# A change to a kernel

A Trainium2 kernel in raw Bass. Each change is traced through the code before it is run; then its result is given, and at the end why.

## The inputs

From the reference program:

~~~python
D_MODEL = 1024
BATCH = 1
SEQ = 128
DEPTH = 2
DEC_BATCH = 1
DEC_SEQ = 512
PAST_LEN = 128
GRID_W = 64
N_MIXERS = 2
N_DA = (DEPTH + 1) // 2
N_ML = DEPTH // 2
DA_HEADS = 8
DA_DK = 64
DA_DV = 2 * DA_DK
DA_QK = DA_HEADS * 2 * DA_DK
DA_V = DA_HEADS * DA_DV
ML_HEADS = 4
ML_DK = D_MODEL // 2 // ML_HEADS
ML_DV = D_MODEL // ML_HEADS
ML_QK = ML_HEADS * ML_DK
ML_V = ML_HEADS * ML_DV
ML_GATES = 2 * 2 * ML_HEADS
ML_IN = 2 * ML_QK + 2 * ML_V + ML_GATES
ML_CHUNK = 64
CONV_W = 3
D_FF = 2816
Q_BLOCK = 128
ROPE_THETA = 10000.0
ALPHA = (2 * DEPTH) ** 0.25
BETA = (8 * DEPTH) ** -0.25
EPS = 1e-5
kernel_name = 'hybrid_diffattn_mlstm_dit_step'
~~~

The reference program's inputs, by name, type and shape:

~~~text
x_prompt: float32 [1, 128, 1024]
x_sample: float32 [1, 512, 1024]
c: float32 [1, 1024]
cache_k: float32 [1, 1, 128, 8, 2, 64]
cache_v: float32 [1, 1, 128, 8, 128]
state_C: float32 [1, 1, 2, 4, 128, 256]
state_n: float32 [1, 1, 2, 4, 128]
state_m: float32 [1, 1, 2, 4]
c_ctx: float32 [1024]
ada_w: float32 [2, 1024, 6144]
ada_b: float32 [2, 6144]
ln_g: float32 [2, 2, 1024]
ln_b: float32 [2, 2, 1024]
da_w_qkv: float32 [1, 1024, 3072]
da_lam: float32 [1, 4, 64]
da_subln: float32 [1, 128]
da_w_o: float32 [1, 1024, 1024]
ml_w_in: float32 [1, 1024, 3088]
ml_conv_w: float32 [1, 3, 1024]
ml_conv_b: float32 [1, 1024]
ml_b_gate: float32 [1, 16]
ml_norm_w: float32 [1, 4, 256]
ml_w_out: float32 [1, 1024, 1024]
ffn_w_up: float32 [2, 1024, 5632]
ffn_conv_w: float32 [2, 3, 5632]
ffn_conv_b: float32 [2, 5632]
ffn_w_down: float32 [2, 2816, 1024]
~~~

## The kernel

This version passes the check below. Parts that the changes do not touch are left out, as marked.

~~~python
import math
from contextlib import ExitStack
import numpy as np
import concourse.bass as bass
from concourse import mybir
F32 = mybir.dt.float32
F32R = mybir.dt.float32r
ALU = mybir.AluOpType
ACT = mybir.ActivationFunctionType
AX = mybir.AxisListType
P = 128
D = 1024
KT = D // P
CTX, LAT = 128, 512
PAST = 128
C0, L0 = 1, CTX + 2
TP = 644
HALF = TP // 2
DFF = 2816
GH = DFF // P // 2
WMAX = GH * P
DA_HEADS, DK = 8, 64
ML_HEADS, MDK, MDV = 4, 128, 256
# ... lines 24 to 29 left out
KSCALE = MDK ** -0.5
NMOD = 6 * KT
AS = KT
NA = DEPTH * NMOD // AS
BUILD = 3
V_ADAB = 0
V_LNG = V_ADAB + DEPTH * NMOD
V_LNB = V_LNG + DEPTH * 2 * KT
V_FCW = V_LNB + DEPTH * 2 * KT
V_FCB = V_FCW + DEPTH * 2 * 3 * 2 * GH
V_MCW = V_FCB + DEPTH * 2 * 2 * GH
V_MCB = V_MCW + 3 * KT
V_SUB = V_MCB + KT
# ... lines 43 to 50 stand in the diff
U_WO = U_QKV + 3 * DA_HEADS
U_FFN0 = U_WO + KT
U_MLIN = U_FFN0 + 2 * (2 * GH + KT)
U_MLOUT = U_MLIN + 6 * ML_HEADS
U_FFN1 = U_MLOUT + KT
U_END = U_FFN1 + 2 * (2 * GH + KT)
# ... lines 57 to 60 left out
PIECES = ((0, 0, L0 - 1, 0, 0), (0, L0 - 1, HALF, L0 - 1, 1), (1, 0, HALF, HALF, 1))
SPANS = ((C0, C0 + CTX, 0), (L0, L0 + LAT, 1))
def _turn_uses():
    order = [("q", 0), ("k", 0)]
# ... lines 65 to 76 left out
    return {u: n for n, u in enumerate(order)}
USE = _turn_uses()
QT = (4, 0, 1, 2, 3)
GROWS = 100
GR = 36
G_MAX, G_E0, G_MIN, G_WS = 0, 5, 10, 15
def _ml_uses():
    order = []
    for h in range(ML_HEADS):
# ... lines 86 to 96 left out
        order += [("n", h), ("t", 5 * h + 2), ("t", 5 * h + 3)]
    order += [("t", 5 * ML_HEADS - 1), ("c", ML_HEADS - 1), ("s", ML_HEADS - 1)]
    return {u: n for n, u in enumerate(order)}
MUSE = _ml_uses()
def _ml_unit(what, h):
    if what in "qk":
# ... lines 103 to 108 stand in the diff
        def sb(name, shape, dt=F32, scope=ctx):
            return scope.enter_context(nc.sbuf_tensor(name, shape, dt))
        def ps(name, shape, scope=ctx):
            return scope.enter_context(nc.psum_tensor(name, shape, F32))
        def sem(name):
            return ctx.enter_context(nc.semaphore(name))
# ... lines 115 to 120 left out
        vec = sb("vec", [P, NV])
        ident = sb("ident", [P, P])
# ... lines 123 to 130 left out
        nst = sb("nst", [P, 2, ML_HEADS])
# ... lines 132 to 134 left out
        rs = sb("rs", [P, 2, HALF])
# ... lines 136 to 173 left out
        with ExitStack() as s:
            O32m = sb("O32m", [P, KT, TP], F32, s)
# ... lines 176 to 189 left out
            vc = sb("vc", [P, MDV + 2], F32, s)
            kw = sb("kw", [P, 2, P], F32, s)
            c0 = sb("c0", [P, 2, MDV], F32, s)
            cst = c0
            ab = sb("ab", [P, 2, 3 * P], F32, s)
            am = sb("am", [P, 2, 5 * P], F32, s)
# ... lines 196 to 205 stand in the diff
            sig = sb("sig", [P, 2, TP], F32, s)
            gr = [O32m[0:GR, k, :] for k in range(6)]
        pj = [ps(f"pj{k}", [P, 2, 512]) for k in range(1)]
        with ExitStack() as s:
            pj.append(ps("pj1", [P, 2, 512], s))
            st_mu = ps("st_mu", [P, 2, 512], s)
# ... lines 212 to 220 left out
        with ExitStack() as s:
            mS = ps("mS", [P, 2, 512], s)
# ... lines 223 to 227 left out
        w_hi, w_lo = sem("w_hi"), sem("w_lo")
# ... lines 229 to 248 left out
        t_full, t_free = sem("t_full"), sem("t_free")
        at_hi = sem("at_hi")
        roped, qk_hi, qk_ready, v_hi = (sem(n) for n in ("roped", "qk_hi", "qk_ready", "v_hi"))
        kv_out = [sem("k_out"), sem("v_out")]
        ck_split, sc_part = sem("ck_split"), sem("sc_part")
# ... lines 254 to 264 stand in the diff
        block = ctx.enter_context(nc.Block())
        def U(v):
            return v // 2, v % 2
        def loop(eng, n, body):
            with eng.Fori(0, n) as i:
                body(i)
        @block.sync
        def _(sp):
            sp.dma_start(vec[:, :], a["vecs"]).then_inc(vec_in, 16)
            sp.dma_start(ident[:, :], a["mats"][:, 0]).then_inc(const_in, 16)
            def load(src, pair, k, width, first=False):
                if not first:
                    sp.wait_ge(w_lo, 2 * pair + k - 1)
                sp.dma_start(wraw[k][:, 0:width], src).then_inc(w_landed[k], 16)
            def load_mod():
                w = a["w_ada"]
                for u in range(AS):
                    sp.dma_start(awr[u][:, :, :].rearrange("p a n -> p (a n)"), w[u]).then_inc(aw_landed[u], 16)
                sp.dma_start(X[:, :, :], a["xT"]).then_inc(xin, 16)
                def body(i):
                    for k in range(AS):
                        sp.wait_ge(aw_lo, AS * i + k + 1)
                        sp.dma_start(awr[k][:, :, :].rearrange("p a n -> p (a n)"), w[bass.ds(AS * i + AS + k, 1)].rearrange(
                            "a p n -> p (a n)")).then_inc(aw_landed[k], 16)
                loop(sp, NA - 1, body)
            def load_run(w, base, n, width, at=0):
                def body(i):
                    for k in range(2):
                        load(w[bass.ds(2 * i + k + at, 1)].rearrange("a p n -> p (a n)"), base // 2 + i, k, width)
                loop(sp, n // 2, body)
            load_mod()
            sp.dma_start(perm[:, :], a["mats"][:, 1]).then_inc(perm_in, 16)
            sp.dma_start(rope[:, :, :], a["rope"]).then_inc(rope_in, 16)
            for k in range(2):
                load(a["w_qkv"][k], 0, k, D, first=True)
            load_run(a["w_qkv"], 2, 3 * DA_HEADS - 2, D, at=2)
            load_run(a["w_wo"], U_WO, KT, D)
            def load_ffn(layer, base):
                for half in range(2):
                    b = base + half * (2 * GH + KT)
                    load_run(a["w_up"], b, 2 * GH, D, at=(2 * layer + half) * 2 * GH)
# ... lines 306 to 313 stand in the diff
            sp.dma_start(o["state_n"], nst[:, :, :].rearrange("p d h -> p (d h)")).then_inc(out_done, 16)
            for d in range(2):
                sp.dma_start(o["state_m"][4 * d:4 * d + 4].rearrange("(a c) -> a c", c=1), mst[32 * d:32 * d + 4, :]).then_inc(out_done, 16)
            for j in range(KT):
                sp.wait_ge(y_ready, j + 1)
                sp.dma_start(o["yT"][:, j], X[:, j, :]).then_inc(out_done, 16)
            sp.wait_ge(out_done, 16 * (KT + 3))
            for w in range(2):
                sp.wait_ge(kv_out[w], 16 * DA_HEADS)
            sp.wait_ge(c_out, 32 * ML_HEADS)
        @block.gpsimd
        def _(pool):
            nc.gpsimd.memset(ones[:, :], 1.0)
            nc.gpsimd.memset(mean_w[:, :], 1.0 / D).then_inc(ones_ready, 1)
            def split_run(base, n, width):
                def body(i):
                    for k in range(2):
                        pool.wait_ge(w_hi, base + 2 * i + k + 1)
                        nc.gpsimd.tensor_tensor(wlo[k][:, 0:width], wraw[k][:, 0:width],
                                                whi[k][:, 0:width].bitcast(F32), ALU.subtract).then_inc(w_lo, 1)
                loop(pool, n // 2, body)
            def split_ffn(base, n, first):
                b = base + 2 * GH + KT
                for j in range(KT):
                    split_one(base + first + j, D)
                    residual(j)
                split_run(base + first + KT, 2 * GH - first - KT, D)
                split_run(base + 2 * GH, KT, WMAX)
                split_run(b, 2 * GH, D)
                out_split(b + 2 * GH, n, WMAX, 0)
            def output_lo(src, h_inst):
                def body(j):
                    pool.wait_ge(h_hi, KT * h_inst + j + 1)
                    lo, x, hi = (t[:, bass.ds(j, 1), :].rearrange("p a t -> p (a t)") for t in (Hl, src, Hh))
                    nc.gpsimd.tensor_tensor(lo, x, hi.bitcast(F32), ALU.subtract).then_inc(o_ready, 1)
                loop(pool, KT, body)
            def out_split(base, n, width, first):
                for i in range(first, KT):
                    k = i % 2
                    pool.wait_ge(w_hi, base + i + 1)
                    nc.gpsimd.tensor_tensor(wlo[k][:, 0:width], wraw[k][:, 0:width],
                                            whi[k][:, 0:width].bitcast(F32), ALU.subtract).then_inc(w_lo, 1)
# ... lines 356 to 368 left out
            def h_lo(inst):
                for j in range(KT):
                    pool.wait_ge(h_hi, KT * inst + j + 1)
                    nc.gpsimd.tensor_tensor(Hl[:, j, :], h32[j % 2][:, :], Hh[:, j, :].bitcast(F32), ALU.subtract).then_inc(h_ready, 1)
# ... lines 373 to 375 left out
            def split_one(v, width):
                pool.wait_ge(w_hi, v + 1)
                nc.gpsimd.tensor_tensor(wlo[v % 2][:, 0:width], wraw[v % 2][:, 0:width],
                                        whi[v % 2][:, 0:width].bitcast(F32), ALU.subtract).then_inc(w_lo, 1)
            split_run(U_QKV, 3 * DA_HEADS + 2, D)
            output_lo(O32, 1)
            out_split(U_WO, 0, D, 2)
            split_run(U_FFN0, 2, D)
            h_lo(2)
            split_ffn(U_FFN0, 1, 2)
            split_run(U_MLIN, 2, D)
            h_lo(3)
            for j in range(KT):
                split_one(U_MLIN + 2 + j, D)
                residual(j)
            split_run(U_MLIN + 2 + KT, 6 * ML_HEADS - KT, D)
            output_lo(O32m, 4)
            out_split(U_MLOUT, 2, D, 2)
            split_run(U_FFN1, 2, D)
# ... lines 395 to 397 left out
        def _(pe):
            mm = nc.tensor.matmul
            def tile(pair, k, ks, n_k=KT, src=None, pairs=1, read=None):
# ... lines 401 to 409 left out
                for j in ks:
                    wh, wl = whi[k][:, j * P:(j + 1) * P], wlo[k][:, j * P:(j + 1) * P]
                    for n, (w, x) in enumerate(((wh, hi), (wh, lo), (wl, hi))):
# ... lines 413 to 423 left out
            def modulation():
                pe.wait_ge(cond_ready, 1)
                def turn_rows(n, slot):
                    pe.wait_ge(row_copied, n + 1)
                    for q in range(4):
                        at = 4 * n + q
# ... lines 430 to 665 left out
            def rows(h, d):
                pe.wait_ge(a_ready, 1)
                m_wait(("a", 2 * h + d))
                r = slice(32 * d, 32 * d + ML_HEADS)
                pick_h = ident[r, 32 * d + h:32 * d + h + 1].to_broadcast([ML_HEADS, P])
                mm(flatT[:, 0:LAT], pick_h, Ar[r, L0:L0 + LAT], start=True, stop=True)
                mm(flatT[:, LAT:LAT + P], pick_h, Ar[r, C0:C0 + CTX], start=True, stop=True).then_inc(mt_full, 1)
            def gate_tables():
                pe.wait_ge(gx_ready, 1)
                m_wait(("g", 0))
                for q, t in enumerate((3, 4, 5)):
                    for i in range(5):
                        c = L0 + i * P if i < 4 else C0
                        at = 64 * (5 * q + i)
                        nc.tensor.transpose(flatT[:, at:at + GR], gr[t][:, c:c + P], ident[0:GR, 0:GR])
                nc.tensor.transpose(flatT[:, 64 * G_WS:64 * G_WS + GR], gr[1][:, C0:C0 + CTX], ident[0:GR, 0:GR]).then_inc(mt_full, 1)
# ... lines 682 to 699 left out
            def m_turn_v(h, w):
                pe.wait_ge(pj_copied, MCOP + _ml_unit(f"v{w}", h) + 1)
# ... lines 702 to 706 left out
            def m_turn_k(h):
                m_wait(("k", h))
                nc.tensor.transpose(flatT[:, 0:P], h32[1][:, C0:C0 + CTX], ident[:, :]).then_inc(mt_full, 1)
# ... lines 710 to 822 left out
            pe.wait_ge(wg_ready, 1)
            pe.wait_ge(pj_added, 2 + 3 * KT)
            for j in range(KT):
                pe.wait_ge(h_ready, KT * 2 + j + 1)
                g_last = gates(j)
                if j == KT - 1:
                    g_last.then_inc(g_done, 1)
# ... lines 830 to 838 left out
        def _(act):
            fn = nc.scalar.activation
            def split(pair, k, width=D, guard=True):
# ... lines 842 to 844 left out
                nc.scalar.copy(whi[k][:, 0:width], wraw[k][:, 0:width]).then_inc(w_hi, 1)
# ... lines 846 to 859 left out
            def square(n, j):
# ... lines 861 to 863 left out
                fn(sqj[j % 2][:, :], X[:, j, :], ACT.Square).then_inc(sq_ready, 1)
            def layer_norm(n):
                nc.scalar.preload_act_table_set("natural_log_exp_and_others")
                act.wait_ge(mu_done, n + 1)
                fn(rs[:, :, :], st_mu[:, :, 0:HALF], ACT.Square).then_inc(musq_ready, 1)
# ... lines 869 to 871 left out
                fn(rs[:, :, :], rs[:, :, :], ACT.Exp, scale=-0.5).then_inc(rstd_ready, 1)
                act.drain()
                nc.scalar.copy(st_va[:, :, 0:HALF], rs[:, :, :]).then_inc(rstd_psum, 1)
# ... lines 875 to 889 left out
            def ffn(layer, base, last=False):
                for half in range(2):
                    b = base + half * (2 * GH + KT)
                    cnt = (2 * layer + half) * GH
                    def body(i, width=D):
# ... lines 895 to 901 left out
                        fn(fsg[:, :], fcv[0][:, :], ACT.Silu).then_inc(silu_ready, 1)
                        act.wait_ge(prod_ready, cnt + i + 1)
                        g = Gh[:, bass.ds(i, 1), :].rearrange("p a t -> p (a t)") if not isinstance(i, int) else Gh[:, i, :]
                        nc.scalar.copy(g, fpr[:, :]).then_inc(g_hi, 1)
# ... lines 906 to 917 left out
            nc.scalar.copy(condr[:, :, 0:2], cond[:, :, :]).then_inc(cond_hi, 1)
            def modulation(i, build=False):
                for k in range(AS):
# ... lines 921 to 923 left out
                    nc.scalar.copy(ahi[k % 4][:, :, :], awr[k][:, :, :]).then_inc(aw_hi, 1)
                    if build and k == 1:
                        x, hh = (t[:, bass.ds(i - BUILD, 1), :].rearrange("p a t -> p (a t)") for t in (X, Hh))
                        act.wait_ge(h_ready, i - BUILD)
                        for t0, t1, m in SPANS:
                            fn(h32[0][:, t0:t1], x[:, t0:t1], ACT.Identity, scale=la[:, bass.ds(i - BUILD, 1), m],
                               bias=lb[:, bass.ds(i - BUILD, 1), m])
                        act.drain()
                        nc.scalar.copy(hh, h32[0][:, :]).then_inc(h_hi, 1)
                    if build and k == 4:
                        fn(x, x, ACT.Copy, scale=ALPHA).then_inc(x_scaled, 1)
# ... lines 935 to 954 left out
            def turned(h, st):
                act.wait_ge(t_full, USE["t", 5 * h + st] + 1)
                if st == 0:
                    nc.scalar.copy(Aph[:, :], psT[:, 0, 0:CTX]).then_inc(at_hi, 1)
# ... lines 959 to 978 left out
            def q_hi(n):
                act.wait_ge(roped, 2 * n + 1)
                nc.scalar.copy(Qh[n % 2][:, :], h32[0][:, :]).then_inc(qk_hi, 1)
            def cache_hi(n):
                act.wait_ge(ckv_in, 32 * (n + 1))
                nc.scalar.copy(Kh[n % 2][:, L0 + LAT:KW], ckv[:, 0, :])
                nc.scalar.copy(Vh[n % 2][:, 4, :], ckv[:, 1, :]).then_inc(ckc_hi, 1)
            def k_hi(n):
                act.wait_ge(roped, 2 * n + 2)
                nc.scalar.copy(Kh[n % 2][:, 0:L0 + LAT], h32[1][:, 0:L0 + LAT]).then_inc(qk_hi, 1)
            def values_hi(h):
                act.wait_ge(t_full, USE["v", h] + 1)
                t = psT[:, :, :].rearrange("p a b -> p (a b)")[:, 0:5 * P].rearrange("p (c q) -> p c q", c=5)
                nc.scalar.copy(Vh[h % 2][:, 0:4, :], t[:, 0:4, :])
                nc.scalar.copy(Vh[h % 2][:, 5, :], t[:, 4, :]).then_inc(v_hi, 1)
            def output_hi(src, done, tiles, per=1):
                for j in tiles:
                    act.wait_ge(done, j // per + 1)
                    nc.scalar.copy(Hh[:, j, :], src[:, j, :]).then_inc(h_hi, 1)
            def o_out(h, span, w):
                act.wait_ge(o_full, 2 * h + w + 1)
                nc.scalar.copy(O32[:, h, span[0]:span[1]], psO[:, 0:span[1] - span[0]]).then_inc(o_free, 1)
            def o_square(h):
                act.drain()
                fn(ss[:, :], O32[:, h, :], ACT.Square).then_inc(osq_ready, 1)
            def rms(h):
                act.wait_ge(t_full, USE["r", h] + 1)
                fn(rs[:, :, :], psT[:, :, 0:HALF], ACT.Ln, scale=1.0 / P, bias=EPS).then_inc(t_free, 1)
                act.drain()
                fn(rs[:, :, :], rs[:, :, :], ACT.Exp, scale=-0.5).then_inc(rms_ready, 1)
# ... lines 1009 to 1055 left out
            fn(lam[:, 2:4], lam[:, 0:2], ACT.Exp).then_inc(lam_exp, 1)
# ... lines 1057 to 1071 left out
            o_out(DA_HEADS - 1, (L0, L0 + LAT), 1)
            o_square(DA_HEADS - 1)
            rms(DA_HEADS - 1)
            output_hi(O32, onorm, (KT - 1,))
            acc_tiles(U_WO, 0, D, D)
            layer_norm(0)
# ... lines 1078 to 1089 stand in the diff
            def mevac(what, h, dst):
                v = U_MLIN + _ml_unit(what, h)
                evac(v // 2, v % 2, dst)
                v += 2
                split(v // 2, v % 2)
            def m_exps(h, st):
# ... lines 1096 to 1101 left out
                for d in range(2):
                    bias = gq[:, G_MAX + i, d, h:h + 1]
                    at = 0 if i == 4 else i * P
                    if i < 4 and d == 0 and i > 0:
                        fn(mW[:, 0, 0:i * P], ab[:, 0, 0:i * P], ACT.Exp, bias=bias)
                    if i < 4 and d == 1 and i < 3:
                        fn(mW[:, 1, (i + 1) * P:LAT], ab[:, 1, i * P:3 * P], ACT.Exp, bias=bias)
                    last = fn(mW[:, d, at:at + P], am[:, d, i * P:(i + 1) * P], ACT.Exp, bias=bias)
                last.then_inc(me_ready, 1)
            def m_ab(h, d):
                act.wait_ge(mt_full, MUSE["a", 2 * h + d] + 1)
                nc.scalar.copy(ab[:, d, :], flat[:, d * P:d * P + 3 * P]).then_inc(ab_ready, 1)
            def m_turned(h, st):
                i = QT[st]
                act.wait_ge(mt_full, MUSE["t", 5 * h + st] + 1)
                if i == 4:
                    nc.scalar.copy(mAph[:, :], flat[:, 0:P]).then_inc(mat_hi, 1)
                else:
                    c = (i % 2) * P
                    nc.scalar.copy(mAh[:, :, c:c + P], flat[:, 0:6 * P].rearrange("p (c q) -> p c q", c=6)).then_inc(mat_hi, 1)
            def m_out(h, part):
# ... lines 1123 to 1125 left out
                at, w = (C0, P) if part == 0 else (L0 + (part - 1) * 2 * P, 2 * P)
                nc.scalar.copy(hO[:, :, at:at + w], mO[:, :, 0:w]).then_inc(mo_free, 1)
            def m_silu(h, w):
                act.wait_ge(mconv, 2 * h + w + 1)
                fn(h32[w][:, :], h32[w][:, :], ACT.Silu).then_inc(msilu, 1)
            def m_q_hi(h):
# ... lines 1132 to 1134 left out
                nc.scalar.copy(mQh[:, :], h32[0][:, :]).then_inc(mq_hi, 1)
            def m_k_hi(h):
                n0 = vec[:, V_N0:V_N0 + 2 * ML_HEADS].rearrange("p (d h) -> p d h", d=2)[:, :, h]
                act.wait_ge(msilu, 2 * h + 2)
                nc.scalar.copy(mKh[:, 0:TP - 2], h32[1][:, 0:TP - 2])
                nc.scalar.copy(mKh[:, TP - 2 + P:TP + P], n0).then_inc(mq_hi, 1)
            def m_v_hi(h, w):
                act.wait_ge(mt_full, MUSE["v", 2 * h + w] + 1)
                t = flat[:, 0:5 * P].rearrange("p (c q) -> p c q", c=5)
                nc.scalar.copy(vc[:, w * P:(w + 1) * P], t[:, 4, :])
                nc.scalar.copy(mVh[:, :, w * P:(w + 1) * P], t).then_inc(mv_hi, 1)
            def m_load_c(h):
                act.dma_start(c0[:, :, :], a["state_C"][:, h]).then_inc(c0_in, 16)
            def m_c_hi(h):
                act.wait_ge(c0_in, 16 * (h + 1))
                nc.scalar.copy(mCh[:, :, :], c0[:, :, :]).then_inc(mc_hi, 1)
            def m_states(h):
                act.wait_ge(mt_full, MUSE["n", h] + 1)
                act.wait_ge(c0_split, h + 1)
                nc.scalar.copy(nst[:, :, h:h + 1], mT[:, :, MDV:MDV + 1])
                nc.scalar.copy(cst[:, :, :], mT[:, :, 0:MDV]).then_inc(mt_free, 1)
# ... lines 1156 to 1158 left out
            def m_squares(h):
                act.wait_ge(mt_free, MUSE["c", h] + 1)
                fn(ss[:, :], hO[:, 0, :], ACT.Square)
                fn(rs[:, :, :].rearrange("p a b -> p (a b)"), hO[:, 1, :], ACT.Square).then_inc(msq_ready, 1)
            def m_rstd(h):
                act.wait_ge(mt_full, MUSE["s", h] + 1)
                fn(rs[:, :, :], mT[:, :, 0:HALF], ACT.Ln, scale=1.0 / MDV, bias=EPS).then_inc(mt_free, 1)
                act.drain()
                fn(rs[:, :, :], rs[:, :, :], ACT.Exp, scale=-0.5).then_inc(mrstd, 1)
            def m_sigmoid(t):
                act.drain()
                fn(t, t, ACT.Sigmoid).then_inc(sig_ready, 1)
                table()
            def m_head(h):
                prev, last = h > 0, h + 1 == ML_HEADS
# ... lines 1174 to 1179 left out
                if prev:
                    m_ab(h, 0)
                    act.wait_ge(mk_ready, h + 1)
                    mevac("v0", h, h32[0][:, :])
# ... lines 1184 to 1188 left out
                    mevac("v1", h, h32[1][:, :])
                    m_out(h - 1, 2)
                    m_sigmoid(sig[:, :, :])
                else:
                    act.wait_ge(mk_ready, h + 1)
                    mevac("v0", h, h32[0][:, :])
# ... lines 1195 to 1199 left out
                    mevac("v1", h, h32[1][:, :])
# ... lines 1201 to 1218 left out
                if last:
                    m_sigmoid(h32t[:, :, :])
                    act.wait_ge(tile_done, U_MLOUT)
                    output_hi(O32m, mout_done, range(0, 2), per=2)
                    m_out(h, 1)
                    output_hi(O32m, mout_done, range(2, 6), per=2)
# ... lines 1225 to 1229 left out
                else:
# ... lines 1231 to 1234 left out
                    m_q_hi(h + 1)
                    m_turned(h, 3)
                    m_k_hi(h + 1)
                    mevac("o0", h, sig[:, 0, :])
                    act.wait_ge(c_out, 32 * (h + 1))
                    m_load_c(h + 1)
# ... lines 1241 to 1247 stand in the diff
                fn(gr[1][:, C0:C0 + CTX], Ar[0:GR, C0:C0 + CTX], ACT.Exp, bias=gnb[0:GR, :]).then_inc(gx_ready, 1)
            mevac("q", 0, sx[:, 1:TP + 1])
            act.wait_ge(ax_ready, 1)
            fn(gr[2], gr[2], ACT.Exp, scale=-1.0)
            act.drain()
            fn(gr[2], gr[2], ACT.Ln, bias=1.0).then_inc(ln_ready, 1)
# ... lines 1254 to 1261 left out
            for h in range(ML_HEADS):
                m_head(h)
            output_hi(O32m, mout_done, range(6, 8), per=2)
            act.wait_ge(c_out, 32 * ML_HEADS)
            acc_tiles(U_MLOUT, 2, D, D)
# ... lines 1267 to 1270 left out
            for j in range(KT):
                act.wait_ge(xn_ready, KT * 3 + j + 1)
                fn(X[:, j, :], X[:, j, :], ACT.Identity, scale=xa[:, j:j + 1], bias=xb[:, j:j + 1]).then_inc(y_ready, 1)
        @block.vector
        def _(dve):
            tt, ts, stt = nc.vector.tensor_tensor, nc.vector.tensor_scalar, nc.vector.scalar_tensor_tensor
            def col(i, n=1):
                return vec[:, bass.ds(i, n)] if not isinstance(i, int) else vec[:, i:i + n]
            def add_bias(pm, t0, t1):
                b = vec[:, V_ADAB + t0:V_ADAB + t1]
# ... lines 1281 to 1287 left out
            def modulation(i, build=False):
                for k in range(AS):
                    dve.wait_ge(aw_hi, AS * i + k + 1)
                    tt(alo[k % 4][:, :, :], awr[k][:, :, :], ahi[k % 4][:, :, :].bitcast(F32), ALU.subtract).then_inc(aw_lo, 1)
                    if k == 3:
                        if not isinstance(i, int) or i > 0:
                            copy_rows(2 * i - 1, 1)
                        if build:
                            hl, hh = (h[:, bass.ds(i - BUILD, 1), :].rearrange("p a t -> p (a t)") for h in (Hl, Hh))
                            dve.wait_ge(h_hi, i - (BUILD - 1))
                            tt(hl, h32[0][:, :], hh.bitcast(F32), ALU.subtract).then_inc(h_ready, 1)
                copy_rows(2 * i, 0)
            def mod(layer, which):
                at = layer * NMOD + which * KT
                return mods[:, at:at + KT, :]
            def coefficients(ln, shift=None, scale=None):
                at = (2 * ln[0] + ln[1]) * KT
                g, b = vec[:, V_LNG + at:V_LNG + at + KT], vec[:, V_LNB + at:V_LNB + at + KT]
                if shift is None:
                    ts(xa[:, :], g, 1.0, None, ALU.mult)
                    ts(xb[:, :], b, 1.0, None, ALU.mult)
                    dve.drain()
                    return
                ts(xa[:, :], g, ALPHA, None, ALU.mult)
                ts(xb[:, :], b, ALPHA, None, ALU.mult)
                ts(la[:, :, :], scale, 1.0, None, ALU.add)
# ... lines 1314 to 1323 left out
            def gated(base, gate, acc):
# ... lines 1325 to 1329 left out
                def tile(j, k):
                    dve.wait_ge(tile_done, base + j + 1)
                    for bank, c0, c1, at, m in PIECES:
                        x = X[:, bass.ds(j, 1), at:at + c1 - c0].rearrange("p a t -> p (a t)")
                        gt = mods[:, bass.ds(gate + j, 1), m]
                        last = stt(out=x, in0=pj[k][:, bank, c0:c1], scalar=gt, in1=x, op0=ALU.mult, op1=ALU.add)
# ... lines 1336 to 1349 left out
            def layer_norm(n):
# ... lines 1351 to 1355 left out
                ts(sx[:, 0:TP], sx[:, 0:TP], 0.0, EPS, ALU.max, ALU.add).then_inc(var_ready, 1)
# ... lines 1357 to 1359 left out
                for j in range(KT):
# ... lines 1361 to 1363 left out
                    tt(x, x, st_mu[:, :, 0:HALF], ALU.subtract).then_inc(xn_ready, 1)
            def ffn(layer, base):
# ... lines 1366 to 1369 left out
                for half in range(2):
# ... lines 1371 to 1375 left out
                    def body(i):
# ... lines 1377 to 1392 left out
                        tt(gl, fpr[:, :], gh.bitcast(F32), ALU.subtract).then_inc(g_ready, 1)
# ... lines 1394 to 1407 left out
            tt(condr[:, :, 2:4], cond[:, :, :], condr[:, :, 0:2].bitcast(F32), ALU.subtract).then_inc(cond_ready, 1)
# ... lines 1409 to 1415 left out
            ts(lb[:, :, :], mod(0, 0), 1.0, None, ALU.mult).then_inc(coef_ready, 1)
# ... lines 1417 to 1433 left out
            def nmax(h, st):
# ... lines 1435 to 1439 left out
                ts(sm[:, 2:4], sm[:, 0:2], -QSCALE, None, ALU.mult).then_inc(nmax_ready, 1)
            def combine(h, st):
# ... lines 1442 to 1448 left out
                ts(p_[:, 0, 0:w], p_[:, 0, 0:w], sm[:, 6:7], None, ALU.mult)
                dve.drain()
                stt(out=p_[:, 0, 0:w], in0=p_[:, 1, 0:w], scalar=sm[:, 8:9], in1=p_[:, 0, 0:w], op0=ALU.mult,
                    op1=ALU.add).then_inc(att_ready, 1)
            def turned(h, st):
                dve.wait_ge(at_hi, 5 * h + st + 1)
                if st == 0:
                    tt(Apl[:, :], psT[:, 0, 0:CTX], Aph[:, :].bitcast(F32), ALU.subtract).then_inc(t_free, 1)
                else:
                    i = QT[st]
                    t = psT[:, :, :].rearrange("p a b -> p (a b)")[:, 0:5 * P].rearrange("p (c q) -> p c q", c=5)
                    tt(Al[:, :, i * P:(i + 1) * P], t, Ah[:, :, i * P:(i + 1) * P].bitcast(F32), ALU.subtract).then_inc(t_free, 1)
# ... lines 1461 to 1469 left out
            def q_lo(n):
                dve.wait_ge(qk_hi, 2 * n + 1)
                tt(Ql[n % 2][:, :], h32[0][:, :], Qh[n % 2][:, :].bitcast(F32), ALU.subtract).then_inc(qk_ready, 1)
            def k_lo(n):
                par = n % 2
                dve.wait_ge(ckc_hi, n + 1)
                tt(Kl[par][:, L0 + LAT:KW], ckv[:, 0, :], Kh[par][:, L0 + LAT:KW].bitcast(F32), ALU.subtract)
                tt(Vl[par][:, 4, :], ckv[:, 1, :], Vh[par][:, 4, :].bitcast(F32), ALU.subtract).then_inc(ck_split, 1)
                dve.wait_ge(qk_hi, 2 * n + 2)
                tt(Kl[par][:, 0:L0 + LAT], h32[1][:, 0:L0 + LAT], Kh[par][:, 0:L0 + LAT].bitcast(F32),
                   ALU.subtract).then_inc(qk_ready, 1)
            def values_lo(n):
# ... lines 1482 to 1484 left out
                tt(Vl[par][:, 0:4, :], t[:, 0:4, :], Vh[par][:, 0:4, :].bitcast(F32), ALU.subtract)
                tt(Vl[par][:, 5, :], t[:, 4, :], Vh[par][:, 5, :].bitcast(F32), ALU.subtract).then_inc(t_free, 1)
            def normalise(h):
                dve.wait_ge(rms_ready, h + 1)
                stt(out=O32[:, h, :], in0=O32[:, h, :], scalar=lam[:, 6:7], in1=rs[:, :, :].rearrange("p a b -> p (a b)"),
# ... lines 1490 to 1529 left out
            normalise(DA_HEADS - 1)
            coefficients((0, 0), mod(0, 3), mod(0, 4))
            dve.wait_ge(x_scaled, KT)
            gated(U_WO, 2 * KT, True)
            for w in range(2):
# ... lines 1535 to 1542 stand in the diff
            dve.wait_ge(tri_in, 16)
            nc.vector.memset(sx[:, 0:1], 0.0)
            nc.vector.memset(sx[:, TP + 1:TP + 2], 0.0)
            ts(mKh[:, TP - 2:TP - 2 + P], ident[:, :], 1.0, None, ALU.mult)
            ts(mKl[:, TP - 2:TP - 2 + P], ident[:, :], 0.0, None, ALU.mult)
            flat = mT[:, :, :].rearrange("p a b -> p (a b)")
            scan = nc.vector.tensor_tensor_scan
            lat, ctx_ = slice(L0, L0 + LAT), slice(C0, C0 + CTX)
            lat_rev, ctx_rev = slice(L0 + LAT - 1, L0 - 1, -1), slice(C0 + CTX - 1, C0 - 1, -1)
            back = slice(32, GR)
            def gate_rows():
                dve.wait_ge(g_copied, 1)
                stt(out=gr[2], in0=gr[0], scalar=-1.0, in1=gr[0], op0=ALU.mult, op1=ALU.max).then_inc(ax_ready, 1)
                m_conv(0, 0)
                dve.wait_ge(ln_ready, 1)
                stt(out=gr[0], in0=gr[0], scalar=0.0, in1=gr[2], op0=ALU.min, op1=ALU.subtract)
                dve.drain()
                ones_ = ones[0:GR, 0:1]
                b = gr[2]
                ts(b, gr[0], 1.0, None, ALU.mult)
                dve.drain()
                for span in (lat, ctx_):
                    scan(b[:, span], ones_.to_broadcast([GR, span.stop - span.start]), gr[0][:, span], 0.0, ALU.mult, ALU.add)
                dve.drain()
                for span, rev in ((lat, lat_rev), (ctx_, ctx_rev)):
                    scan(O32m[back, 2, rev], ones[back, 0:1].to_broadcast([4, span.stop - span.start]), O32m[back, 0, rev], 0.0,
                         ALU.mult, ALU.add)
                dve.drain()
                tt(Ar[0:GR, :], gr[1], b, ALU.subtract).then_inc(a_ready, 1)
                dve.drain()
# ... lines 1573 to 1582 stand in the diff
                for d, c in ((0, C0 + CTX - 1), (1, C0)):
                    r = slice(32 * d, 32 * d + 4)
                    ts(gnb[r, :], O32m[r, 3, c:c + 1], -1.0, math.log(KSCALE), ALU.mult, ALU.add)
                    last = tt(mst[r, :], O32m[r, 3, c:c + 1], O32m[r, 2, c:c + 1], ALU.add)
                last.then_inc(gm_ready, 1)
                dve.drain()
            def gate_tables():
                dve.wait_ge(mt_full, MUSE["g", 0] + 1)
                t = flat.rearrange("p (s d c) -> p s d c", s=16, d=2)
                nc.vector.tensor_copy(gq[:, :, :, :], t[:, :, :, 0:ML_HEADS]).then_inc(mt_free, 1)
                dve.drain()
                ts(gq[:, 0:5, :, :], gq[:, 0:5, :, :], -1.0, None, ALU.mult).then_inc(gq_ready, 1)
                dve.drain()
            def m_mask(h, d):
# ... lines 1597 to 1600 left out
                tt(am[:, d, :].rearrange("p (i k) -> p i k", i=5), t, trm[:, d, None, :].to_broadcast([P, 5, P]),
                   ALU.add).then_inc(mt_free, 1)
            def m_combine(h, st):
# ... lines 1604 to 1607 left out
                for d in range(2):
                    a_, b_ = w[d]
                    stt(out=mW[:, d, a_:b_], in0=mS[:, 0, a_:b_], scalar=KSCALE, in1=mW[:, d, a_:b_], op0=ALU.mult, op1=ALU.mult,
                        accum_out=mdn[:, d:d + 1])
                e0 = gq[:, G_E0 + i, :, h]
                if i < 4:
                    tt(mdn[:, 2:4], e0, mS[:, 1, P:P + 2], ALU.mult)
# ... lines 1615 to 1618 left out
                stt(out=mdn[:, 4:6], in0=mdn[:, 0:2], scalar=-1.0, in1=mdn[:, 0:2], op0=ALU.mult, op1=ALU.max)
# ... lines 1620 to 1627 left out
                if i < 4:
                    tt(mdn[:, 8:10], mdn[:, 6:8], e0, ALU.mult)
                    dve.drain()
                    for d in range(2):
                        ts(mA[:, (4 + d) * P:(5 + d) * P], mS[:, 1, 0:P], mdn[:, 8 + d:9 + d], None, ALU.mult)
                    if i < 3:
                        ts(mA[:, (i + 1) * P:LAT], mW[:, 1, (i + 1) * P:LAT], mdn[:, 7:8], None, ALU.mult)
                d0 = 0 if i == 4 else i * P
                ts(mA[:, 0:d0 + P], mW[:, 0, 0:d0 + P], mdn[:, 6:7], None, ALU.mult)
                dve.drain()
                stt(out=mA[:, d0:d0 + P], in0=mW[:, 1, d0:d0 + P], scalar=mdn[:, 7:8], in1=mA[:, d0:d0 + P], op0=ALU.mult,
                    op1=ALU.add).then_inc(ma_ready, 1)
            def m_turned(h, st):
                i = QT[st]
                dve.wait_ge(mat_hi, 5 * h + st + 1)
                if i == 4:
                    tt(mApl[:, :], flat[:, 0:P], mAph[:, :].bitcast(F32), ALU.subtract).then_inc(mt_free, 1)
                else:
                    c = (i % 2) * P
                    tt(mAl[:, :, c:c + P], flat[:, 0:6 * P].rearrange("p (c q) -> p c q", c=6),
                       mAh[:, :, c:c + P].bitcast(F32), ALU.subtract).then_inc(mt_free, 1)
            def m_conv(h, w):
                dve.wait_ge(pj_copied, MCOP + _ml_unit("qk"[w], h) + 1)
# ... lines 1651 to 1654 left out
                ts(c[:, :], sx[:, 1:TP + 1], tap[1], col(V_MCB + 4 * w + h), ALU.mult, ALU.add)
                dve.drain()
                stt(out=c[:, :], in0=sx[:, 0:TP], scalar=tap[0], in1=c[:, :], op0=ALU.mult, op1=ALU.add)
                dve.drain()
                stt(out=c[:, :], in0=sx[:, 2:TP + 2], scalar=tap[2], in1=c[:, :], op0=ALU.mult,
                    op1=ALU.add).then_inc(mconv, 1)
            def m_q_lo(h):
                dve.wait_ge(mq_hi, 2 * h + 1)
                tt(mQl[:, :], h32[0][:, :], mQh[:, :].bitcast(F32), ALU.subtract)
            def m_k_lo(h):
                n0 = vec[:, V_N0:V_N0 + 2 * ML_HEADS].rearrange("p (d h) -> p d h", d=2)[:, :, h]
                dve.wait_ge(mq_hi, 2 * h + 2)
                tt(mKl[:, TP - 2 + P:TP + P], n0, mKh[:, TP - 2 + P:TP + P].bitcast(F32), ALU.subtract)
                tt(mKl[:, 0:TP - 2], h32[1][:, 0:TP - 2], mKh[:, 0:TP - 2].bitcast(F32), ALU.subtract).then_inc(mk_ready, 1)
            def m_v_lo(h, w):
                dve.wait_ge(mv_hi, 2 * h + w + 1)
                t = flat[:, 0:5 * P].rearrange("p (c q) -> p c q", c=5)
                tt(mVl[:, :, w * P:(w + 1) * P], t, mVh[:, :, w * P:(w + 1) * P].bitcast(F32), ALU.subtract).then_inc(mt_free, 1)
            def m_c_lo(h):
                dve.wait_ge(mc_hi, h + 1)
                tt(mCl[:, :, :], c0[:, :, :], mCh[:, :, :].bitcast(F32), ALU.subtract).then_inc(c0_split, 1)
            def m_weights(h):
                dve.wait_ge(mt_full, MUSE["k", h] + 1)
                for d in range(2):
                    last = ts(kw[:, d, :], flat[:, 0:P], gq[:, G_WS, d, h:h + 1], None, ALU.mult)
                last.then_inc(mt_free, 1)
            def m_centre(h):
                dve.wait_ge(mt_full, MUSE["c", h] + 1)
                for w in range(2):
                    x = hO[:, w, :].rearrange("p (a b) -> p a b", a=2)
                    last = stt(out=x, in0=mT[:, :, 0:HALF], scalar=-1.0 / MDV, in1=x, op0=ALU.mult, op1=ALU.add)
                last.then_inc(mt_free, 1)
            def m_final(h):
                gate = h32t if h + 1 == ML_HEADS else sig
                dve.wait_ge(mrstd, h + 1)
                dve.wait_ge(sig_ready, h + 1)
                for w in range(2):
                    stt(out=hO[:, w, :], in0=hO[:, w, :], scalar=col(V_MNW + 2 * h + w), in1=rs[:, :, :].rearrange("p a b -> p (a b)"),
                        op0=ALU.mult, op1=ALU.mult)
                dve.drain()
                for w in range(2):
                    last = tt(O32m[:, 2 * h + w, :], hO[:, w, :], gate[:, w, :], ALU.mult)
                last.then_inc(mout_done, 1)
            def m_head(h):
                prev, last = h > 0, h + 1 == ML_HEADS
# ... lines 1700 to 1731 left out
            gate_rows()
# ... lines 1733 to 1735 left out
            for h in range(ML_HEADS):
                m_head(h)
            m_turned(ML_HEADS - 1, 4)
            m_centre(ML_HEADS - 1)
            m_final(ML_HEADS - 1)
# ... lines 1741 to 1744 left out
            dve.wait_ge(c_out, 32 * ML_HEADS)
            ffn(1, U_FFN1)
            layer_norm(3)
def _rope_tables():
    nf = DK // 4
    inv = (np.float32(10000.0) ** (-np.arange(nf, dtype=np.float32) / np.float32(nf))).astype(np.float32)
    tok = np.arange(LAT)
    pos = np.stack([tok // GRID_W, tok % GRID_W]).astype(np.float32)
    t = np.zeros((P, 2, LAT), np.float32)
    for p in range(P):
        d = p % DK
        ang = pos[d // (2 * nf)] * inv[d % nf]
        t[p, 0] = np.cos(ang)
        t[p, 1] = np.sin(ang) * (-1.0 if d % (2 * nf) < nf else 1.0)
# ... lines 1759 to 1769 stand in the diff
def _layout(x):
    xT = np.zeros((P, KT, TP), np.float32)
    feat = lambda t: t.T.reshape(KT, P, -1).transpose(1, 0, 2)
    xT[:, :, C0:C0 + CTX] = feat(x["x_prompt"][0])
    xT[:, :, L0:L0 + LAT] = feat(x["x_sample"][0])
    cols = lambda v: v.reshape(-1, P).T
    order = [[t for j in range(h * GH, (h + 1) * GH) for t in (j, 2 * GH + j)] for h in range(2)]
    pick = lambda v, h: cols(v)[:, order[h]]
    fcw, fcb = x["ffn_conv_w"], x["ffn_conv_b"]
    rows = lambda v: np.broadcast_to(v.reshape(1, -1), (P, v.size))
    vec = [cols(x["ada_b"])] + [cols(x["ln_g"]), cols(x["ln_b"])]
# ... lines 1781 to 1802 stand in the diff
        "w_ada": np.ascontiguousarray(x["ada_w"].reshape(DEPTH, KT // 2, 2, P, NMOD // 4, 512).transpose(
            0, 4, 1, 3, 2, 5)).reshape(DEPTH * NMOD, P, 2 * 512),
        "w_qkv": _units(x["da_w_qkv"][0], heads, KT),
        "w_wo": _units(x["da_w_o"][0], list(range(KT)), KT),
        "w_up": np.concatenate([_units(x["ffn_w_up"][l], order[h], KT) for l in range(DEPTH) for h in range(2)]),
# ... lines 1808 to 1814 stand in the diff
        "state_C": np.ascontiguousarray(x["state_C"][0, 0].transpose(2, 1, 0, 3)),
    }
_OUTS = {"yT": (P, KT, TP), "cache_kT": (DA_HEADS, P, CTX), "cache_vT": (DA_HEADS, P, CTX),
         "state_C": (2 * ML_HEADS, P, MDV), "state_n": (P, 2 * ML_HEADS), "state_m": (2 * ML_HEADS,)}
def kernel(**inputs):
    import concourse.bacc as _bacc
    from concourse.bass_utils import run_bass_kernel_spmd as _run
    nc = _bacc.Bacc("TRN2", target_bir_lowering=False, num_devices=1)
    arrays = {f"in_{n}": v for n, v in _layout({n: np.asarray(v) for n, v in inputs.items()}).items()}
# ... lines 1824 to 1827 left out
    y = r["out_yT"].transpose(2, 1, 0).reshape(TP, D)
    return (np.ascontiguousarray(y[None, C0:C0 + CTX]), np.ascontiguousarray(y[None, L0:L0 + LAT]),
            np.ascontiguousarray(r["out_cache_kT"].transpose(2, 0, 1)).reshape(1, 1, CTX, DA_HEADS, 2, DK),
            np.ascontiguousarray(r["out_cache_vT"].transpose(2, 0, 1)).reshape(1, 1, CTX, DA_HEADS, 2 * DK),
            r["out_state_C"].reshape(1, 1, 2, ML_HEADS, MDK, MDV), np.ascontiguousarray(r["out_state_n"].T).reshape(1, 1, 2, ML_HEADS, MDK),
            r["out_state_m"].reshape(1, 1, 2, ML_HEADS))
~~~

## The check

Each version is built for the chip and then run in the instruction-level simulator with its race detector on. The run must end, and the outputs must be finite and agree with the reference within bounds. A version can fail by a data race, a semaphore race, a deadlock, NaN or inf, wrong values, a read of memory that it has not written, or a refusal by the build. The simulator fills memory that was never written with NaN and refuses most reads of bytes that still belong to an earlier tile.

## Change 1, to the kernel above

~~~diff
--- before.py
+++ after.py
@@ -43,8 +43,8 @@
 V_MNW = V_SUB + 1
 V_N0 = V_MNW + KT
 V_M0 = V_N0 + 2 * ML_HEADS
-V_BG = V_M0 + 1
-V_LAM = V_BG + 1
+V_BG = V_M0 + 2 * ML_HEADS
+V_LAM = V_BG + 16
 V_COND = V_LAM + 4 * DK
 NV = V_COND + 2 * KT
 U_QKV = 0
@@ -103,6 +103,9 @@
         return (0 if h == 0 else 6 * h - 2) + "qk".index(what)
     o = 4 if h < ML_HEADS - 1 else 2
     return 2 + 6 * h + (int(what[1]) if what[0] == "v" else o + int(what[1]))
+ML_ORDER = [at for _, at in sorted((_ml_unit(what, h), 6 * h + c) for h in range(ML_HEADS)
+                                   for c, what in enumerate(("q", "k", "v0", "v1", "o0", "o1")))]
+GCOL = ((0, 4), (32, 12), (64, 0), (96, 8))
 def hybrid_step(nc, a, o):
     ctx = ExitStack()
     with ctx:
@@ -196,10 +199,13 @@
             gq = sb("gq", [P, 16, 2, ML_HEADS], F32, s)
             mdn = sb("mdn", [P, 12], F32, s)
             gnb = sb("gnb", [P, 1], F32, s)
+            gbias = sb("gbias", [P, 1], F32, s)
+            gm0 = sb("gm0", [P, 1], F32, s)
+            gtmp = sb("gtmp", [P, 4], F32, s)
             Ar = sb("Ar", [P, TP], F32, s)
             trm = sb("trm", [P, 2, P], F32, s)
             with ExitStack() as g:
-                wgf = sb("wgf", [P, KT, GROWS], F32, g)
+                wgf = sb("wgf", [P, KT, 16], F32, g)
                 wgh = sb("wgh", [P, KT, GROWS], F32R, g)
                 wgl = sb("wgl", [P, KT, GROWS], F32R, g)
             hO = sb("hO", [P, 2, TP], F32, s)
@@ -254,11 +260,11 @@
         ckc_hi = sem("ckc_hi")
         o_full, o_free, osq_ready, onorm, rms_ready = (
             sem(n) for n in ("o_full", "o_free", "osq_ready", "onorm", "rms_ready"))
-        (wg_in, tri_in, wgh_ready, wg_ready, g_done, g_copied, ax_ready, ln_ready, lf_ready, a_ready, gm_ready, gx_ready,
+        (wg_in, wg_clear, tri_in, wgh_ready, wg_ready, g_done, g_copied, ax_ready, ln_ready, lf_ready, a_ready, gm_ready, gx_ready,
          gq_ready, ab_ready, mt_full, mt_free, ms_done, ma_ready, mk_ready, me_ready, mat_hi, mo_full, mo_free,
          msq_ready, mrstd, mconv, msilu, mq_hi, ml_split, mc_hi, c0_in, c0_split, mv_hi, c_out, mout_done, sig_ready) = (
             sem(n) for n in (
-                "wg_in", "tri_in", "wgh_ready", "wg_ready", "g_done", "g_copied", "ax_ready", "ln_ready", "lf_ready", "a_ready",
+                "wg_in", "wg_clear", "tri_in", "wgh_ready", "wg_ready", "g_done", "g_copied", "ax_ready", "ln_ready", "lf_ready", "a_ready",
                 "gm_ready", "gx_ready", "gq_ready", "ab_ready", "mt_full", "mt_free", "ms_done", "ma_ready", "mk_ready",
                 "me_ready", "mat_hi", "mo_full", "mo_free", "msq_ready", "mrstd", "mconv", "msilu", "mq_hi",
                 "ml_split", "mc_hi", "c0_in", "c0_split", "mv_hi", "c_out", "mout_done", "sig_ready"))
@@ -306,8 +312,9 @@
                     load_run(a["w_dn"], b + 2 * GH, KT, WMAX, at=(2 * layer + half) * KT)
             load_ffn(0, U_FFN0)
             sp.dma_start(wgf[:, :, :], a["w_gate"]).then_inc(wg_in, 16)
-            sp.dma_start(trm[:, :, :], a["mats"][:, 2:4]).then_inc(tri_in, 16)
-            load_run(a["w_mlin"], U_MLIN, 2, D)
+            sp.dma_start(trm[:, :, :], a["mats"][:, 4:6]).then_inc(tri_in, 16)
+            for v, at in enumerate(ML_ORDER):
+                load(a["w_mlin"][at], (U_MLIN + v) // 2, v % 2, D)
             load_run(a["w_mlin"], U_MLIN + 2, 6 * ML_HEADS - 2, D, at=2)
             load_run(a["w_mlout"], U_MLOUT, KT, D)
             load_ffn(1, U_FFN1)
@@ -1078,12 +1085,15 @@
             h_build(2, 0)
             ffn(0, U_FFN0, last=False)
             act.wait_ge(wg_in, 16)
-            nc.scalar.copy(wgh[:, :, :], wgf[:, :, :]).then_inc(wgh_ready, 1)
+            act.wait_ge(wg_clear, 1)
+            for r, c in GCOL:
+                last = nc.scalar.copy(wgh[:, :, r:r + 4], wgf[:, :, c:c + 4])
+            last.then_inc(wgh_ready, 1)
             layer_norm(1)
             h_build(3, 1)
             act.wait_ge(g_done, 1)
-            fn(gr[0], mS[0:GR, :, 0:HALF], ACT.Identity, bias=vec[0:GR, V_BG:V_BG + 1])
-            fn(gr[1], mS[64:64 + GR, :, 0:HALF], ACT.Identity, bias=vec[64:64 + GR, V_BG:V_BG + 1]).then_inc(g_copied, 1)
+            fn(gr[0], mS[0:GR, :, 0:HALF], ACT.Identity, bias=gbias[0:GR, :])
+            fn(gr[1], mS[64:64 + GR, :, 0:HALF], ACT.Identity, bias=gbias[64:64 + GR, :]).then_inc(g_copied, 1)
             flat = mT[:, :, :].rearrange("p a b -> p (a b)")
             def table():
                 nc.scalar.preload_act_table_set("natural_log_exp_and_others")
@@ -1241,7 +1251,7 @@
                     mevac("o1", h, sig[:, 1, :])
             def gate_exps():
                 act.wait_ge(gm_ready, 1)
-                m0 = vec[0:GR, V_M0:V_M0 + 1]
+                m0 = gm0[0:GR, :]
                 fn(gr[4][:, L0:TP], gr[3][:, L0:TP], ACT.Exp, scale=-1.0, bias=m0)
                 fn(gr[4][:, 0:L0], gr[3][:, 0:L0], ACT.Exp, scale=-1.0)
                 fn(gr[5], gr[5], ACT.Exp, scale=-1.0)
@@ -1535,8 +1545,29 @@
                 dve.wait_ge(kv_out[w], 16 * DA_HEADS)
             layer_norm(0)
             ffn(0, U_FFN0)
+            def gate_columns():
+                nc.vector.memset(gbias[0:64, :], 30.0)
+                nc.vector.memset(gbias[64:P, :], 0.0)
+                nc.vector.memset(gm0[:, :], 0.0)
+                dve.drain()
+                for r, c in GCOL:
+                    stt(out=gtmp[r:r + 4, :], in0=vec[r:r + 4, V_BG + c:V_BG + c + 4], scalar=1.0, in1=ident[r:r + 4, r:r + 4],
+                        op0=ALU.mult, op1=ALU.mult, accum_out=gbias[r:r + 4, :])
+                dve.drain()
+                for d in range(2):
+                    r, c = 32 * d, V_M0 + ML_HEADS * d
+                    stt(out=gtmp[r:r + 4, :], in0=vec[r:r + 4, c:c + 4], scalar=1.0, in1=ident[r:r + 4, r:r + 4],
+                        op0=ALU.mult, op1=ALU.mult, accum_out=gm0[r:r + 4, :])
+                dve.drain()
+            dve.wait_ge(wg_in, 16)
+            nc.vector.memset(wgl[:, :, :].bitcast(F32), 0.0)
+            dve.drain()
+            ts(wgh[:, :, :], wgl[:, :, :].bitcast(F32), 0.0, None, ALU.mult).then_inc(wg_clear, 1)
+            gate_columns()
             dve.wait_ge(wgh_ready, 1)
-            tt(wgl[:, :, :], wgf[:, :, :], wgh[:, :, :].bitcast(F32), ALU.subtract).then_inc(wg_ready, 1)
+            for r, c in GCOL:
+                last = tt(wgl[:, :, r:r + 4], wgf[:, :, c:c + 4], wgh[:, :, r:r + 4].bitcast(F32), ALU.subtract)
+            last.then_inc(wg_ready, 1)
             layer_norm(1)
             nc.vector.memset(vc[:, MDV:MDV + 2], 1.0)
             nc.vector.memset(gnb[:, :], 0.0)
@@ -1573,10 +1604,10 @@
                 mx = gr[3]
                 ts(mx, Ar[0:GR, :], 1.0, None, ALU.mult)
                 dve.drain()
-                scan(mx[:, lat], Ar[0:GR, lat], Ar[0:GR, lat], vec[0:GR, V_M0:V_M0 + 1], ALU.max, ALU.max)
+                scan(mx[:, lat], Ar[0:GR, lat], Ar[0:GR, lat], gm0[0:GR, :], ALU.max, ALU.max)
                 scan(mx[:, ctx_], Ar[0:GR, ctx_], Ar[0:GR, ctx_], 0.0, ALU.max, ALU.max)
                 dve.drain()
-                scan(O32m[back, 3, lat_rev], Ar[back, lat_rev], Ar[back, lat_rev], vec[back, V_M0:V_M0 + 1], ALU.max, ALU.max)
+                scan(O32m[back, 3, lat_rev], Ar[back, lat_rev], Ar[back, lat_rev], gm0[back, :], ALU.max, ALU.max)
                 scan(O32m[back, 3, ctx_rev], Ar[back, ctx_rev], Ar[back, ctx_rev], 0.0, ALU.max, ALU.max)
                 dve.drain()
                 tt(gr[5], mx, b, ALU.add)
@@ -1759,11 +1790,13 @@
     return t
 def _matrices():
     i = np.arange(P)
-    m = np.zeros((P, 4, P), np.float32)
+    m = np.zeros((P, 6, P), np.float32)
     m[i, 0, i] = 1.0
     m[i, 1, i ^ (DK // 4)] = 1.0
-    m[:, 2] = np.where(i[None, :] <= i[:, None], 0.0, -1e30)
-    m[:, 3] = np.where(i[None, :] >= i[:, None], 0.0, -1e30)
+    m[:, 2] = i[:, None] <= i[None, :]
+    m[:, 3] = i[:, None] >= i[None, :]
+    m[:, 4] = np.where(i[None, :] <= i[:, None], 0.0, -1e30)
+    m[:, 5] = np.where(i[None, :] >= i[:, None], 0.0, -1e30)
     return m
 def _units(w, tiles, kt):
     return np.ascontiguousarray(w.reshape(kt, P, -1, P).transpose(2, 1, 0, 3)[tiles].reshape(len(tiles), P, kt * P))
@@ -1781,22 +1814,12 @@
     vec += [pick(fcw[l, t], h) for l in range(DEPTH) for h in range(2) for t in range(3)]
     vec += [pick(fcb[l], h) for l in range(DEPTH) for h in range(2)]
     vec += [cols(x["ml_conv_w"][0]), cols(x["ml_conv_b"][0]), cols(x["da_subln"][0]), cols(x["ml_norm_w"][0])]
-    gate_rows = lambda g: [(32 * d + 64 * (1 - g) + h, 8 * d + 4 * g + h) for d in range(2) for h in range(ML_HEADS)]
-    m0, bg = np.zeros((P, 1), np.float32), np.full((P, 1), 30.0, np.float32)
-    bg[64:] = 0.0
-    m0[[r for r, _ in gate_rows(1)], 0] = x["state_m"][0, 0].reshape(-1)
-    wg = np.zeros((KT, P, GROWS), np.float32)
-    for r, c in gate_rows(0) + gate_rows(1):
-        bg[r, 0] = x["ml_b_gate"][0][c]
-        wg[:, :, r] = x["ml_w_in"][0][:, 3072 + c].reshape(KT, P)
-    vec += [x["state_n"][0, 0].reshape(-1, MDK).T, m0, bg, rows(x["da_lam"][0])]
+    vec += [x["state_n"][0, 0].reshape(-1, MDK).T, rows(x["state_m"][0, 0]), rows(x["ml_b_gate"][0]), rows(x["da_lam"][0])]
     vec += [np.stack([cols(x["c_ctx"]), cols(x["c"][0])], axis=-1).reshape(P, 2 * KT)]
     vecs = np.ascontiguousarray(np.concatenate(vec, axis=1))
     assert vecs.shape[1] == NV, (vecs.shape, NV)
     heads = [t for h in range(DA_HEADS) for t in (h, DA_HEADS + h, 2 * DA_HEADS + h)]
-    mlin = [0, ML_HEADS]
-    for h in range(ML_HEADS):
-        mlin += [8 + 2 * h, 9 + 2 * h] + ([h + 1, ML_HEADS + h + 1] if h + 1 < ML_HEADS else []) + [16 + 2 * h, 17 + 2 * h]
+    mlin = [t for h in range(ML_HEADS) for t in (h, ML_HEADS + h, 8 + 2 * h, 9 + 2 * h, 16 + 2 * h, 17 + 2 * h)]
     wm = x["ml_w_in"][0]
     return {
         "xT": xT, "vecs": vecs, "mats": _matrices(), "rope": _rope_tables(),
@@ -1808,7 +1831,7 @@
         "w_dn": np.concatenate([_units(x["ffn_w_down"][l][h * WMAX:(h + 1) * WMAX], list(range(KT)), GH)
                                 for l in range(DEPTH) for h in range(2)]),
         "w_mlin": _units(np.ascontiguousarray(wm[:, :3072]), mlin, KT),
-        "w_gate": np.ascontiguousarray(wg.transpose(1, 0, 2)),
+        "w_gate": np.ascontiguousarray(wm[:, 3072:].reshape(KT, P, 16).transpose(1, 0, 2)),
         "w_mlout": _units(x["ml_w_out"][0], list(range(KT)), KT),
         "cache_kT": np.ascontiguousarray(x["cache_k"][0, 0].reshape(PAST, DA_HEADS, P).transpose(1, 2, 0)),
         "cache_v": np.ascontiguousarray(x["cache_v"][0, 0].transpose(1, 0, 2)),
~~~

### Trace

1. Hunks in order.
 - `V_BG`, `V_LAM` offsets: 8 columns for state_m and 16 for gate biases.
 - `ML_ORDER`, `GCOL`: new Python tables.
 - SBUF: `gbias`, `gm0`, `gtmp` new; `wgf` shrinks from 100 to 16 columns per k.
 - Semaphore `wg_clear` added, names and tuple both.
 - Sync queue: `trm` reads `mats[:, 4:6]`; `load_run(..., U_MLIN, 2, D)` becomes a loop over `ML_ORDER`; the next `load_run` stays as context.
 - Scalar: waits on `wg_clear`, four copies into `wgh`, biases from `gbias`, `m0` from `gm0`.
 - Vector: `gate_columns`, zeroing of `wgl`/`wgh`, four subtracts, scans seeded by `gm0`.
 - Host: six matrices, vec rows, natural `mlin` order, 16-column `w_gate`.

2. Vec layout. `rows(x["state_m"][0, 0])` gives 8 columns, `rows(x["ml_b_gate"][0])` gives 16, then `da_lam`. Do the offsets follow? `V_BG = V_M0 + 2 * ML_HEADS` and `V_LAM = V_BG + 16` do, and the host assert on `NV` agrees. The vec tile grows by 22 floats, 88 bytes; `wgf` loses 8*84*4 = 2688 bytes. Space is no concern.

3. Gate placement. The old map put d=0,g=1 at row 0 from column 4; d=1,g=1 at row 32 from 12; d=0,g=0 at row 64 from 0; d=1,g=0 at row 96 from 8. `GCOL = ((0, 4), (32, 12), (64, 0), (96, 8))` equals it. `m0` was at rows 32d+h from state_m[4d+h]; `c = V_M0 + ML_HEADS * d` with the diagonal of `ident[r:r+4, r:r+4]` selects the same value. Defaults 30 and 0 come from the memsets, with a drain before the `accum_out` writes to the same bytes.

4. Operands of the new Vector instructions. All start at 0, 32, 64 or 96, and both tensor inputs of each stt lie in one quadrant, so the cross-quadrant hang in the Trainium skill's VectorE page does not arise. In the last subtracts `wgf[:, :, c:c+4]` and `wgh` both span partitions from 0. `ident` and `vec` were loaded long before.

5. Can Scalar copy into `wgh` before the zeroing, or Vector read it early? Vector: memset `wgl`, drain, `ts(wgh, ...)` increments `wg_clear`. Scalar: `act.wait_ge(wg_clear, 1)`, then four copies, the last incrementing `wgh_ready`. Vector waits for `wgh_ready`, subtracts, increments `wg_ready`. The three-way chain has no cycle: Vector's clearing does not wait on Scalar's copies. The zeros come from `wgl` that was just written, so 0 * 0 is finite. The Scalar queue is FIFO and the last copy carries the increment.

6. `gbias` on Scalar: read after `g_done`, which the PE raises after `pe.wait_ge(wg_ready, 1)`, which Vector raises after `gate_columns()` and its drain. `gm0` on Scalar is read after `gm_ready`, later still. Both are ordered.

7. `ML_ORDER`. `_ml_unit`: q0=0, k0=1, v0/v1 of head 0 = 2,3, q1=4, k1=5, o of head 0 = 6,7, head 1 v = 8,9, ..., head 3 v = 20,21 and o = 22,23. This is a bijection on 0..23, and host index 6h+c matches the new `mlin`. The 24 loads of the new loop carry the right weights.

8. How many loads follow? With GH=11, KT=8: U_WO=24, U_FFN0=32, U_MLIN=32+60=92, U_MLOUT=92+24=116. The new loop `for v, at in enumerate(ML_ORDER)` issues v=0..23, that is units 92..115, all of them. Yet the context line `load_run(a["w_mlin"], U_MLIN + 2, 6 * ML_HEADS - 2, D, at=2)` remains, issuing 22 further loads as units 94..115. Is anything holding these back?

9. The guard is `sp.wait_ge(w_lo, 2 * pair + k - 1)`. First trip, v=0: pair 46, k 0, waits w_lo >= 91, so unit 90, the previous holder of wraw[0], is split. Middle trip, v=12: unit 104, w_lo >= 103. Last trips: v=22 waits w_lo >= 113, writes wraw[0]; v=23 waits w_lo >= 114, writes wraw[1]. Then the leftover run: unit 94, wraw[0], waits w_lo >= 93, already met. Unit 95, wraw[1], waits w_lo >= 94, met. Everything through unit 115 asks at most w_lo >= 114, met too. So 22 DMAs are issued at once with no effective wait.

10. What do they hit? When w_lo reaches 114, units up to 113 are split. Unit 114 in wraw[0] still has to be read by Scalar (`nc.scalar.copy(whi[k]..., wraw[k]...)`, then w_hi) and by GpSimd (`wraw[k]` minus `whi[k]`, then w_lo to 115). Unit 115's load into wraw[1] has just been issued. The second copy of "94" writes wraw[0] with nothing ordering it after those reads, and the second "95" writes wraw[1] beside the in-flight load of unit 115. The Trainium skill's DMA page says that two DMAs on one queue do not complete in order, so queue position closes neither. The repeats also overlap each other, eleven per buffer.

11. Semaphore side. Each repeat also adds 16 to `w_landed[k]`. The wait inside `split` is left out, but a count on that semaphore can then be met by increments of different DMAs. Later the mlout loads of units 116.. would also be read too early, the counts being 11*16 ahead. That is a semaphore race as well, plus wrong weights if the run went on. Nothing extra waits, so no deadlock comes from surplus increments.

12. Weighing. The gate rewrite holds. The surviving `load_run` overwrites wraw[0] and wraw[1] while Scalar, GpSimd and an earlier DMA still use them, on every schedule, since its guards are already satisfied. The unordered memory access is the forecast; the shared `w_landed` count is the rival label, since both arise from the same DMAs. Wrong values would be only a later symptom.

Verdict before the run: it fails with a data race (chance of passing: 3 in 100).

### Result

The version failed with a data race.

~~~text
RaceCondition: Single-core race (core 0)
WRITE(wraw0) without proper synchronization with prior op WRITE(wraw0) that updates w_landed0 to 928, but this WRITE only waited on w_landed0 >= 912. Both are SDMA packets (numbered per (queue, engine) ring, over the whole run, in the order their producers registered them): prior is packets on HWDGE queue of SP (qSPDynamicHW) engines 0,1,2,3,4,5,6,7,8,9,10,11,12,13,14,15 (#217 on engine 0); current is packets on HWDGE queue of SP (qSPDynamicHW) engines 0,1,2,3,4,5,6,7,8,9,10,11,12,13,14,15 (#219 on engine 0): same ring (engine 0), but no packet from #217 up to (not including) #219 carries DMB  [cut]
Prior Instruction I-381 :  SP DMACopy wait:S[w_lo]>=113 out=[dt.float32@wraw0_set:[[1408, 128], [1, 1024]]] in=[dt.float32@in_w_mlin_set+2883584:[[1024, 128], [1, 1024]]] queue=qSPDynamicHW mode=Copy oob_is_err=True cce_op=AluOpType.bypass single_packet=False ant_dge_precooked=True  update:S[w_landed0]+=16
Current Instruction I-404 :  SP DMACopy out=[dt.float32@wraw0_set:[[1408, 128], [1, 1024]], R64[SP_bcreg0_lo:SP_bcreg0_hi]] in=[dt.float32@in_w_mlin_set:R[SP_tmp_402][[1024, 128], [1, 1024]], R64[SP_bcreg0_lo:SP_bcreg0_hi]] queue=qSPDynamicHW mode=Copy oob_is_err=True cce_op=AluOpType.bypass single_packet=False ant_dge_precooked=True  update:S[w_landed0]+=16
~~~

## Trying a fix

Steps 8 to 10 found it: prior I-381 is the load of unit 114, `w_lo` >= 113, the 58th into `wraw0` (58 * 16 = 928); current I-404 belongs to the leftover `load_run(a["w_mlin"], U_MLIN + 2, ...)`. The message is cut after "DMB". Removing that line suffices.

~~~diff
--- before.py
+++ after.py
@@ -316,5 +316,4 @@
             for v, at in enumerate(ML_ORDER):
                 load(a["w_mlin"][at], (U_MLIN + v) // 2, v % 2, D)
-            load_run(a["w_mlin"], U_MLIN + 2, 6 * ML_HEADS - 2, D, at=2)
             load_run(a["w_mlout"], U_MLOUT, KT, D)
             load_ffn(1, U_FFN1)
~~~

Units 92 to 115 are then loaded once each, and the next load, unit 116 into `wraw[0]`, waits for `w_lo` >= 115, after the split of unit 114. The `w_landed` counts fall back to one load per unit. No space is added. The remaining risk is the gate rewrite: zeroing `wgl`, the `accum_out` columns and the reuse of the smaller `wgf` scope. Recounted from the printed lines, these hold. Chance of passing: 90 in 100.

The patched version passed the check.

The run confirms that deleting the leftover `load_run` cures the fault; the patched version was not run on a chip. Nothing of the change is given up, and no order is added. The forecast's "Recounted from the printed lines, these hold" claims too much: the waits before the reads of `ident` and `vec`, and part of the tile allocation behind the `wgf` scope, are left out. The gate rewrite passed only together with the rest.

## Why change 1 failed

The rule that decides is in the Trainium skill's DMA page: a DMA's write is not ordered after the write of an earlier DMA, even on one engine and queue. For DMAs on the SP queue, as here, the order has to come from a wait on the earlier DMA's completion semaphore, or on a count that is reached only after that completion. Before the change the same line followed a run of two units, so unit numbers and guards kept rising. On a chip the writes may land out of order or before the buffer is read, with `w_landed` 176 ahead per buffer (not run).

The trace in hindsight. The forecast was right. Steps 8 to 10 decided it. Step 10 names two unordered writes only on `wraw[1]` and among the repeats; the message reports such a pair on `wraw[0]`, the load of unit 114 and a load of the leftover run, where step 10 named only the reads of unit 114. "Steps 8 to 10 found it" in the section on the fix is therefore true of the fault and not of the exact pair.

Step 12 is false in "still use them, on every schedule": the accesses are unordered on every schedule, but unit 114's load needs only `w_lo >= 113` and may have landed, and even been split, before the repeat is issued.

Step 11 rested its semaphore point on the left-out wait inside `split`; the surplus of 11*16 recounts correctly, and the patched version does not have it. Step 4's claim that `ident` and `vec` were loaded before rests on left-out Vector waits. The patched version keeps the gate rewrite of steps 2 to 6 and passed the check with it.

To carry over. When a change replaces the first of several consecutive load runs, count the units that each run now covers. A guard computed from the unit number protects a buffer only while those numbers rise, so a repeated range passes its waits at once.
